# A change to a kernel

A Trainium2 kernel in raw Bass. Each change is traced through the code before it is run; then its result is given, and at the end why.

## The inputs

From the reference program:

~~~python
D_MODEL = 1024
BATCH = 1
SEQ = 2048
DEPTH = 1
DEC_BATCH = 8
DEC_SEQ = 8
PAST_LEN = 8192
PAGE_SIZE = 128
PLE_DIM = 256
NORM_EPS = 1e-6
GLA_HEADS = 4
GLA_DK = D_MODEL // 2 // GLA_HEADS
GLA_DV = D_MODEL // GLA_HEADS
GLA_KEY = GLA_HEADS * GLA_DK
GLA_VAL = GLA_HEADS * GLA_DV
GLA_LOWRANK = 16
GLA_TAU = 16.0
GLA_CHUNK = 64
DIL_GROUPS = ((128, 1), (512, 4), (2048, 16))
DIL_HEADS = 4
DIL_HD = 128
DIL_WIDTH = DIL_HEADS * DIL_HD
DIL_QKV = len(DIL_GROUPS) * DIL_WIDTH
IN_SPLITS = (GLA_KEY, GLA_KEY, GLA_VAL, GLA_VAL, GLA_LOWRANK,
             DIL_QKV, DIL_QKV, DIL_QKV, DIL_WIDTH, D_MODEL, D_MODEL)
IN_WIDTH = sum(IN_SPLITS)
kernel_name = "gla_dilated_window_gated_hybrid_step"
_drawn_inputs = setup_inputs
def setup_inputs(seed: int = 0) -> dict:
    key = jax.random.key(seed)
    ks = jax.random.split(key, 24)
    f32 = jnp.float32
    nrm = lambda k, shape, sc: jax.random.normal(k, shape, f32) * sc
    buf_len = [min(w, PAST_LEN) for (w, _) in DIL_GROUPS]
    return {
        "x_prompt": nrm(ks[0], (BATCH, SEQ, D_MODEL), 1.0),
        "x_sample": nrm(ks[1], (DEC_BATCH, DEC_SEQ, D_MODEL), 1.0),
        "state_gla": nrm(ks[2], (DEPTH, DEC_BATCH, GLA_HEADS, GLA_DK, GLA_DV), 1.0),
        "cache_kv_w128": nrm(ks[3], (DEPTH, DEC_BATCH, buf_len[0], 2, DIL_HEADS, DIL_HD), 1.0),
        "cache_kv_w512": nrm(ks[4], (DEPTH, DEC_BATCH, buf_len[1], 2, DIL_HEADS, DIL_HD), 1.0),
        "cache_kv_w2048": nrm(ks[5], (DEPTH, DEC_BATCH, buf_len[2], 2, DIL_HEADS, DIL_HD), 1.0),
        "p_prompt": nrm(ks[6], (DEPTH, BATCH, SEQ, PLE_DIM), 1.0),
        "p_sample": nrm(ks[7], (DEPTH, DEC_BATCH, DEC_SEQ, PLE_DIM), 1.0),
        "g_pre": 1.0 + nrm(ks[8], (DEPTH, D_MODEL), 0.02),
        "g_post": 1.0 + nrm(ks[9], (DEPTH, D_MODEL), 0.02),
        "w_in": nrm(ks[10], (DEPTH, D_MODEL, IN_WIDTH), D_MODEL ** -0.5),
        "w_gla_lr": nrm(ks[11], (DEPTH, GLA_LOWRANK, GLA_KEY), GLA_LOWRANK ** -0.5),
        "b_gla_lr": nrm(ks[12], (DEPTH, GLA_KEY), 0.02),
        "g_gla_norm": 1.0 + nrm(ks[13], (DEPTH, GLA_VAL), 0.02),
        "w_gla_branch": nrm(ks[14], (DEPTH, GLA_VAL, D_MODEL), GLA_VAL ** -0.5),
        "w_dil_branch": nrm(ks[15], (DEPTH, DIL_WIDTH, D_MODEL), DIL_WIDTH ** -0.5),
        "w_out": nrm(ks[16], (DEPTH, D_MODEL, D_MODEL), D_MODEL ** -0.5),
        "w_ple_proj": nrm(ks[17], (DEPTH, PLE_DIM, D_MODEL), PLE_DIM ** -0.5),
        "w_ple_gate": nrm(ks[18], (DEPTH, D_MODEL, D_MODEL), D_MODEL ** -0.5),
    }
def setup_inputs(seed=0):
    import zlib
    import numpy as np
    out = dict(_drawn_inputs(seed))
    spreads = {}
    factors = {'g_post': 4.255, 'b_gla_lr': 6.569, 'g_gla_norm': 4.157}
    for name, (base, spread) in spreads.items():
        noise = np.random.default_rng([zlib.crc32(name.encode()), seed]).standard_normal(out[name].shape)
        drawn = base * np.exp(spread * noise) if base else spread * noise
        out[name] = __import__('jax').numpy.asarray(drawn.astype(out[name].dtype))
    for name, factor in factors.items():
        out[name] = (out[name] * factor).astype(out[name].dtype)
    return out
~~~

## The kernel

This version passes the check below. Parts that the changes do not touch are left out, as marked.

~~~python
from contextlib import ExitStack
import math
import numpy as np
import concourse.bass as bass
from concourse import mybir
F32 = mybir.dt.float32
F16 = mybir.dt.float16
ALU = mybir.AluOpType
ACT = mybir.ActivationFunctionType
AX_X = mybir.AxisListType.X
P = 128
BANK = 512
D_MODEL = 1024
# ... lines 14 to 17 left out
TOKENS = SEQ + SAMPLES
TOKEN_TILES = -(-TOKENS // P)
K_TILES = D_MODEL // P
NORM_EPS = 1e-6
HEADS = 4
GLA_DK = 128
GLA_DV = 256
GLA_KEY = HEADS * GLA_DK
GLA_VAL = HEADS * GLA_DV
# ... lines 27 to 31 left out
WINDOWS = ((128, 1), (512, 4), (2048, 16))
GROUPS = len(WINDOWS)
SPAN = 128
# ... lines 35 to 37 left out
PLE = 256
# ... lines 39 to 49 left out
U_WIDTH = U_GB + D_MODEL
COLUMN_TILES = U_WIDTH // BANK
PIECE = 2
# ... lines 53 to 68 left out
        def sb(name, shape, dt=F32):
            return ctx.enter_context(nc.sbuf_tensor(prefix + name, shape, dt))
        def sem(name, start=START):
# ... lines 72 to 80 left out
    before = np.where(j >= i, 0.0, MASKED)
# ... lines 82 to 84 left out
    one = (np.arange(T)[:, None] <= np.arange(T)[None, :]).astype(np.float32)
    return np.tile(one, (1, HEADS))
def causal_quarters():
    one = np.zeros((P, P), np.float32)
    for at in range(0, P, QUAD):
# ... lines 90 to 96 left out
N_CACHE = len(CACHE_BLOCKS)
N_BLOCKS = N_CACHE + 1
NEW_KEYS = GROUPS * DEC_SEQ
# ... lines 100 to 103 left out
def sample_mask():
    mask = np.full((P, KEYS), MASKED, np.float32)
    for t in range(DEC_SEQ):
        one = np.full(KEYS, MASKED, np.float32)
        for n, (g, r) in enumerate(CACHE_BLOCKS):
            window, dil = WINDOWS[g]
            back = window + t - (np.arange(P) * dil + r)
            one[n * P:(n + 1) * P][(back % dil == 0) & (back <= window)] = 0.0
        for g, (window, dil) in enumerate(WINDOWS):
            back = t - np.arange(DEC_SEQ)
            one[N_CACHE * P + g * DEC_SEQ:][:DEC_SEQ][(back >= 0) & (back % dil == 0)] = 0.0
        mask[t::QUAD] = one
    return mask
# ... lines 117 to 122 stand in the diff
         + [U_GG, U_GG + BANK, U_DG, U_GA, U_GA + BANK, U_GB, U_GB + BANK])
TURNED = [U_GQ, U_GK] + [U_DQ + g * WIDTH for g in range(GROUPS)]
# ... lines 125 to 133 left out
CUT_SLOT, CUT_PERIOD = 170, 10
def wait(eng, sem, n):
    if n > 0:
        eng.wait_ge(sem, n)
class Inputs:
    GROUPS = [(BANK // P, P)] * (SEQ // BANK) + [(1, SAMPLES)]
    TILES = BANK // P
    def __init__(self, bind, bank, x_prompt, x_sample, g_pre, identity, xn_hi, xn_lo):
        sb, sem = bind
# ... lines 143 to 152 left out
        def one(x):
            return sem(f"in_{x}", start=0)
        self.g_loaded = one("g_loaded")
# ... lines 156 to 205 left out
    def scale(self, dve, i):
# ... lines 207 to 280 left out
class Gla:
    def __init__(self, core, bind, bank, U, UT, row0, C, halves, steps, period, state_in, state_out, L, w_lr, b_lr, causal, starts,
                 identity, OA, name):
        sb, sem = bind
# ... lines 285 to 318 left out
        def one(x):
            return sem(f"{name}_{x}", start=0)
# ... lines 321 to 357 left out
    def query(self, s, half):
# ... lines 359 to 399 left out
        c, at = divmod(r - 2 + p, p)
        if at == 0 and 1 <= c < self.steps:
            self.load(q, c)
        c, at = divmod(r - p - 1, p)
# ... lines 404 to 500 left out
    def vector(self, dve, r):
# ... lines 502 to 531 left out
        if prepare is not None:
# ... lines 533 to 545 left out
            scale = GLA_DK ** -0.5
# ... lines 547 to 564 left out
class SampleGla:
# ... lines 566 to 570 left out
        sb, sem = bind
# ... lines 572 to 597 left out
        def one(x):
            return sem(f"sample_{x}", start=0)
# ... lines 600 to 626 left out
        i, at = divmod(r - self.FIRST, 2)
# ... lines 628 to 714 left out
    def scalar(self, act, r):
# ... lines 716 to 730 left out
        if r == 3:
            act.wait_ge(self.k_end_turned, 1)
            act.wait_ge(self.qk_turned, 1)
            for s in range(self.SETS):
                act.activation(self.turn[:, s * HEADS:(s + 1) * HEADS, :].rearrange("p n c -> p (n c)"), self.KE[s][:, :],
                               ACT.Copy).then_inc(self.k_end_kept, 1)
        i = self.step(r)
        if i is not None:
# ... lines 739 to 742 left out
            act.activation(self.o[:, h * GLA_DV:(h + 1) * GLA_DV], self.O, ACT.Copy).then_inc(self.o_kept, 1)
# ... lines 744 to 781 left out
class Windows:
    STEPS = HEADS * BLOCKS
    def __init__(self, bind, bank, U, UT, mask_in, identity, OG):
# ... lines 785 to 790 stand in the diff
        self.result = [sb(f"result{s}", [P, BLOCKS, HD + 2]) for s in range(2)]
# ... lines 792 to 795 left out
        self.top = [sb(f"top{s}", [P, 1]) for s in range(2)]
        self.TURN, self.SCORE, self.TURNP, self.OUT = bank[0:4]
        def one(x):
            return sem(f"win_{x}", start=0)
        self.mask_loaded = one("mask_loaded")
        self.q_loaded = [one(f"q_loaded{s}") for s in range(2)]
# ... lines 802 to 806 left out
        self.scored = one("scored")
# ... lines 808 to 814 left out
    def moves(self, g):
        dil = WINDOWS[g][1]
# ... lines 817 to 820 left out
    def pieces(self, dram, tile, g):
        dil = WINDOWS[g][1]
# ... lines 823 to 827 left out
    def load(self, q, g, h):
        s, n = h % 2, g * HEADS + h
        wait(q, self.turned, (n - 1) * BLOCKS)
        at = U_DK + g * WIDTH + h * HD
        for src, dst in self.pieces(self.U[0:SEQ, at:at + HD], self.k[s][:, :, :], g):
            q.dma_start(dst, src).then_inc(self.k_loaded[s], 16)
        wait(q, self.scored, (n - 1) * BLOCKS)
        at = T_DQ + g * WIDTH + h * HD
        q.dma_start(self.qT[s][:, :], self.UT[at:at + HD, :]).then_inc(self.q_loaded[s], 16)
    def queries(self, h, b, dil):
        at = b // dil * dil * SPAN + b % dil
        return self.qT[h % 2][:, at:at + (SPAN - 1) * dil + 1:dil]
# ... lines 840 to 842 left out
        at = U_DV + g * WIDTH + h * HD
        for src, dst in self.pieces(self.U[0:SEQ, at:at + HD], self.v[s][:, :, :], g):
            q.dma_start(dst, src).then_inc(self.v_loaded[s], 16)
    def queue(self, q, g, r):
        if r == -6:
            if g == 0:
                q.dma_start(self.mask[:, :, :], self.mask_in.rearrange("p (a j) -> p a j", a=2)).then_inc(self.mask_loaded, 16)
            self.load(q, g, 0)
            self.load_v(q, g, 0)
        h, at = divmod(r - 6 + BLOCKS, BLOCKS)
# ... lines 853 to 855 left out
        h, at = divmod(r - 5 - BLOCKS, BLOCKS)
# ... lines 857 to 866 left out
    def at(self, g, i):
        h, b = divmod(i, BLOCKS)
        dil = WINDOWS[g][1]
        return g * self.STEPS + i, h, b, 0 if b >= dil else 1, dil
    def tensor(self, pe, g, r):
        if 0 <= r < self.STEPS:
# ... lines 873 to 875 left out
            wait(pe, self.turned_kept, n)
# ... lines 877 to 889 stand in the diff
            wait(pe, self.prob_kept, n)
# ... lines 891 to 893 left out
        if 4 <= r < self.STEPS + 4:
            n, h, b, a, dil = self.at(g, r - 4)
# ... lines 896 to 899 left out
            for i in range(a, 2):
                last = pe.matmul(self.OUT[:, :HD], self.probT[n % 2][:, i, :], self.v[h % 2][:, b - dil * (1 - i), :],
                                 start=(i == a), stop=(i == 1))
            last.then_inc(self.summed, 1)
    def scalar(self, act, g, r):
        if 0 <= r < self.STEPS:
# ... lines 906 to 911 stand in the diff
            act.wait_ge(self.top_ready, n + 1)
            wait(act, self.prob_turned, n - 1)
            result = self.result[h % 2]
            act.activation(self.prob[n % 2][:, a:, :], self.score[n % 2][:, a:, :], ACT.Exp, scale=SCALE,
                           bias=result[:, b, HD:HD + 1], accum_out=result[:, b, HD + 1:HD + 2]).then_inc(self.weighed, 1)
    def vector(self, dve, g, r):
        if 1 <= r < self.STEPS + 1:
            n, h, b, a, _ = self.at(g, r - 1)
            if n == 0:
                dve.wait_ge(self.mask_loaded, 16)
# ... lines 922 to 924 left out
            dve.wait_ge(self.scored, n + 1)
# ... lines 926 to 941 left out
class Samples:
    K_PIECES = [(0, 0, 1), (1, 0, 4), (2, 0, 4), (2, 4, 8)]
    def __init__(self, bind, bank, U, caches, mask_in, identity, OG):
        sb, sem = bind
# ... lines 946 to 957 left out
        self.top = sb("sw_top", [P, 1])
# ... lines 959 to 962 left out
        def one(x):
            return sem(f"sw_{x}", start=0)
        self.mask_loaded = one("mask_loaded")
        self.zeroed = one("zeroed")
        self.q_loaded = one("q_loaded")
# ... lines 968 to 991 left out
    def cached(self, c, part, p):
        g, low, high = self.K_PIECES[p]
        dil = WINDOWS[g][1]
# ... lines 995 to 1050 left out
    def keys(self, n):
        return (P, self.kc[:, n, :], self.vc[:, n, :]) if n < N_CACHE else (NEW_KEYS, self.kn[:, :], self.vn[:, :])
    def tensor(self, pe, r):
# ... lines 1054 to 1064 left out
        for n in self.turned(u):
# ... lines 1066 to 1070 left out
            keys, src, _ = self.keys(n)
# ... lines 1072 to 1092 left out
        for m in {9: (0, 1), 10: (2, 3)}.get(u, ()):
            pe.wait_ge(self.weighed, c + 1)
            wait(pe, self.p_kept, c * SCORE_BANKS + m - 1)
            for n in self.widths(m)[0]:
                keys = P if n < N_CACHE else NEW_KEYS
                last = pe.transpose(self.PT[m % 2][:keys, n % PER_BANK * P:(n % PER_BANK + 1) * P], self.prob[:, n * P:n * P + keys], self.identity[:, :])
            last.then_inc(self.p_turned, 1)
        if u == 12:
# ... lines 1101 to 1103 left out
            for n in range(N_BLOCKS):
                keys, _, src = self.keys(n)
# ... lines 1106 to 1109 left out
    def scalar(self, act, r):
# ... lines 1111 to 1113 left out
        for n in self.turned(u):
            act.wait_ge(self.k_turned, c * N_BLOCKS + n + 1)
            wait(act, self.block_scored, c * N_BLOCKS + n - 1)
            keys = P if n < N_CACHE else NEW_KEYS
            act.activation(self.kT[n % 2][:, :, :keys], self.KT[n % 2][:, :].rearrange("p (h k) -> p h k", h=HEADS)[:, :, :keys],
                           ACT.Copy).then_inc(self.k_kept, 1)
        if u == 8:
            act.wait_ge(self.top_ready, c + 1)
            result = self.result[c % 2]
            act.activation(self.prob[:, :], self.prob[:, :], ACT.Exp, scale=SCALE, bias=result[:, HD:HD + 1],
                           accum_out=result[:, HD + 1:HD + 2]).then_inc(self.weighed, 1)
# ... lines 1125 to 1131 stand in the diff
            return
        s = c % 2
# ... lines 1134 to 1136 left out
               .then_inc(self.q_kept, 1)
        for m in {2: (0,), 4: (1,), 6: (2,), 7: (3,)}.get(u, ()):
# ... lines 1139 to 1144 stand in the diff
            dve.tensor_tensor_reduce(self.prob[:, m * BANK:m * BANK + w], self.SC[m % 2][:, :w], self.mask[:, m * BANK:m * BANK + w],
                                     1.0, MASKED, ALU.add, ALU.max, self.tops[:, m:m + 1]).then_inc(self.masked, 1)
# ... lines 1147 to 1164 left out
class Cutter:
    def __init__(self, bind, weights, g_gla, cut_hi, cut_lo):
# ... lines 1167 to 1173 stand in the diff
        def one(x):
# ... lines 1175 to 1181 stand in the diff
    def at(self, r):
        i, u = divmod(r, CUT_PERIOD)
        return i if u == 0 and 0 <= i < len(self.slices) else None
    def gain(self, i):
# ... lines 1186 to 1196 stand in the diff
            sp.dma_start(self.cut_hi[:, i, :], self.hi[:, :]).then_inc(self.stored, 16)
            sp.dma_start(self.cut_lo[:, i, :], self.lo[:, :]).then_inc(self.stored, 16)
    def done(self, eng):
        wait(eng, self.stored, 32 * len(self.slices))
    def scalar(self, act, r):
        i = self.at(r)
# ... lines 1203 to 1216 stand in the diff
            pool.dma_start(self.gains[:, :], self.g_gla[0].rearrange("(k p) -> p k", p=P)).then_inc(self.gains_loaded, 16)
        pool.wait_ge(self.gains_loaded, 16)
# ... lines 1219 to 1221 left out
        self.sem, self.base = sem, base
# ... lines 1223 to 1225 left out
class Mix:
    TILES = TOKEN_TILES
    TURNS = TILES + 2
    LOAD_SLOT = SAMPLE_SLOT + DEC_BATCH * SAMPLE_PERIOD + 2
# ... lines 1230 to 1237 stand in the diff
        self.staged = staged
        self.U, self.OG, self.OA, self.x_prompt, self.x_sample, self.p_prompt, self.p_sample = U, OG, OA, x_prompt, x_sample, p_prompt, p_sample
        self.cut_hi, self.cut_lo, self.first, self.slices, self.g_post, self.identity = cut_hi, cut_lo, first, slices, g_post, identity
        self.y_prompt, self.y_sample = y_prompt, y_sample
        n_z = (GLA_VAL + WIDTH) // P
        self.split = sum(slices[name] for name in self.FIRST_LOADS)
        self.rest = sum(slices.values()) - self.split
        self.w_hi = [near("w_hi0", [P, self.split, D_MODEL], F16)]
        self.w_lo = [near("w_lo0", [P, self.split, D_MODEL], F16)]
# ... lines 1247 to 1256 left out
        self.peT = [[near(f"peT0{part}", [P, PLE // P, P], F16) for part in "hl"]]
# ... lines 1258 to 1267 left out
        self.G, self.A, self.B, self.C = bank[3:5], bank[5:7], [bank[7], bank[0]], bank[1:3]
        self.weights_loaded = {name: sem(f"weights_loaded_{name}") for name in first}
        self.g_loaded = sem("g_loaded")
# ... lines 1271 to 1309 left out
    def near_bytes(self):
# ... lines 1311 to 1325 stand in the diff
    def branch_bank(self, t):
# ... lines 1327 to 1332 stand in the diff
        return slice(t * P, t * P + self.rows(t))
    def prompt_or_sample(self, t, prompt, sample):
        return prompt[self.at(t), :] if t < self.TILES - 1 else sample.rearrange("b t d -> (b t) d")
    def load_early(self, sp, t):
        rows, at = self.rows(t), self.at(t)
# ... lines 1338 to 1342 left out
    def load_gates(self, sp, t):
        rows, at = self.rows(t), self.at(t)
        sp.dma_start(self.ga[t % 2][:rows, :], self.U[at, U_GA:U_GA + D_MODEL]).then_inc(self.gates_loaded.sem, 16)
        sp.dma_start(self.gb[:rows, :], self.U[at, U_GB:U_GB + D_MODEL]).then_inc(self.gates_loaded.sem, 16)
    def load_x(self, sp, t):
        after(sp, self.y_stored[t % 3], t // 3 * 16)
        sp.dma_start(self.x[t % 3][:self.rows(t), :], self.prompt_or_sample(t, self.x_prompt[0], self.x_sample)).then_inc(self.x_loaded[t % 3].sem, 16)
# ... lines 1350 to 1353 left out
        for part in range(2):
            sp.dma_start_transpose(self.zT[part][:, :, :rows], self.z_row[part][:rows, :]).then_inc(self.z_turned.sem, 16)
    def turn_pe(self, sp, t):
        rows = self.rows(t)
        after(sp, self.z_lo, 3 * (t + 1))
        after(sp, self.proj_made, t - 2)
        for part in range(2):
            sp.dma_start_transpose(self.peT[t % 3][part][:, :, :rows], self.pe_row[part][:rows, :]).then_inc(self.pe_turned.sem, 16)
    def turn_m(self, sp, t):
        rows = self.rows(t)
        after(sp, self.m_lo, t + 1)
        after(sp, self.out_made, t)
        for part in range(2):
            sp.dma_start_transpose(self.mT[part][:, :, :rows], self.m_row[part][:rows, :]).then_inc(self.m_turned.sem, 16)
    def turn_h(self, sp, t):
# ... lines 1369 to 1371 left out
        for part in range(2):
            sp.dma_start_transpose(self.hT[part][:, :, :rows], self.h_row[part][:rows, :]).then_inc(self.h_turned.sem, 16)
    def load_weights(self, q, name, tiles, cut):
        side, at = (0, self.first[name]) if name in self.FIRST_LOADS else (1, self.first[name] - self.split)
# ... lines 1376 to 1380 left out
    def queue_before(self, sp, slot, stores):
        if slot == self.LOAD_SLOT:
            stores.wait_tiles(sp, COLUMN_TILES - 4)
            self.load_early(sp, 0)
        for i, name in enumerate(self.FIRST_LOADS):
            if slot == self.LOAD_SLOT + 4 + 8 * i:
                self.load_weights(sp, name, self.w_hi, self.cut_hi)
                self.load_weights(sp, name, self.w_lo, self.cut_lo)
        if slot == self.TURN_SLOT + 1:
            self.turn_z(sp, 0)
            self.turn_pe(sp, 0)
            self.load_early(sp, 1)
            stores.wait_projected(sp, (COLUMN_TILES - 1) * TOKEN_TILES + 1)
# ... lines 1394 to 1417 stand in the diff
        if self.has(t + 2):
            self.load_early(sp, t + 2)
        if self.has(t + 1):
            after(sp, self.merged, t + 1)
            after(sp, self.m_lo, t)
# ... lines 1423 to 1428 stand in the diff
        for t in range(self.TURNS - 3, self.TILES):
            self.store(sp, t)
        for s in range(3):
            after(sp, self.y_stored[s], len(range(s, self.TILES, 3)) * 16)
# ... lines 1433 to 1435 left out
    def norm_a(self, pool, t):
        rows = self.rows(t)
        after(pool, self.mean_a_ready, (t + 1) * HEADS)
        apart(pool)
        pool.tensor_scalar(self.mean_a[:rows, :], self.mean_a[:rows, :], NORM_EPS, None, ALU.add).then_inc(self.guarded_a.sem, 1)
        after(pool, self.guarded_a, t + 1)
        after(pool, self.z_ready, t)
        pool.tensor_tensor(self.rstd_a[:rows, :], self.mean_a[:rows, :], self.power[:rows, :], ALU.pow).then_inc(self.rstd_a_ready.sem, 1)
    def norm_m(self, pool, t):
# ... lines 1445 to 1454 left out
        after(pool, self.m_step, t * 3 + 3)
# ... lines 1456 to 1462 stand in the diff
    def z_hi_half(self, act, t):
        rows = self.rows(t)
        after(act, self.z_ready, t + 1)
        after(act, self.z_turned, t * 32)
        act.activation(self.z_row[0][:rows, :GLA_VAL], self.oa[:rows, :, :].rearrange("p h c -> p (h c)"), ACT.Copy).then_inc(self.z_hi.sem, 1)
        act.activation(self.z_row[0][:rows, GLA_VAL:], self.dg[:rows, :, :].rearrange("p h c -> p (h c)"), ACT.Copy).then_inc(self.z_hi.sem, 1)
        after(act, self.pe_turned, t * 32)
        act.activation(self.pe_row[0][:rows, :], self.pe_in[:rows, :], ACT.Copy).then_inc(self.z_hi.sem, 1)
    def m_hi_half(self, act, t):
        rows = self.rows(t)
        after(act, self.merged, t + 1)
        after(act, self.m_turned, t * 32)
        act.activation(self.m_row[0][:rows, :], self.ga[t % 2][:rows, :], ACT.Copy).then_inc(self.m_hi.sem, 1)
    def h_hi_half(self, act, t):
# ... lines 1477 to 1479 left out
        act.activation(self.h_row[0][:rows, :], self.x[t % 3][:rows, :], ACT.Copy).then_inc(self.h_hi.sem, 1)
    def ask(self, act, t):
        rows = self.rows(t)
        after(act, self.share_asked, t + 1)
        act.activation(self.share[:rows, :, :], self.share[:rows, :, :], ACT.Exp).then_inc(self.share_made.sem, 1)
    def square_a(self, act, t):
        rows = self.rows(t)
        after(act, self.early_loaded, (t + 1) * 5 * 16)
        after(act, self.rstd_a_ready, t)
        for h in range(HEADS):
            act.activation(self.junk[:rows, :GLA_DV], self.oa[:rows, h, :], ACT.Square, scale=GLA_DV ** -0.5,
                           accum_out=self.mean_a[:rows, h:h + 1]).then_inc(self.mean_a_ready.sem, 1)
            after(act, self.mean_a_ready, t * HEADS + h + 1)
    def silu(self, act, t):
        rows = self.rows(t)
        act.activation(self.gg[:rows, :, :], self.gg[:rows, :, :], ACT.Silu).then_inc(self.silu_ready.sem, 1)
        act.activation(self.dg[:rows, :, :], self.dg[:rows, :, :], ACT.Silu).then_inc(self.silu_ready.sem, 1)
    def open_gates(self, act, t):
        rows = self.rows(t)
        after(act, self.gates_loaded, (t + 1) * 2 * 16)
        act.activation(self.ga[t % 2][:rows, :], self.ga[t % 2][:rows, :], ACT.Sigmoid).then_inc(self.gates_ready.sem, 1)
        act.activation(self.gb[:rows, :], self.gb[:rows, :], ACT.Sigmoid).then_inc(self.gates_ready.sem, 1)
# ... lines 1502 to 1509 left out
    def open_gate(self, act, t):
# ... lines 1511 to 1513 left out
        for n in range(2):
            act.activation(self.gate[:rows, n * BANK:(n + 1) * BANK], self.G[n][:rows, :], ACT.Sigmoid, scale=1.0 / W_SCALE).then_inc(self.gate_ready.sem, 1)
    def scalar_before(self, act, slot):
        if slot == self.PREPARE_SLOT:
            self.ask(act, 0)
            self.square_a(act, 0)
            self.silu(act, 0)
        if slot == self.TURN_SLOT:
# ... lines 1522 to 1542 stand in the diff
        if self.has(t - 1):
            self.square_out(act, t - 1)
            self.h_hi_half(act, t - 1)
        if self.has(t - 2):
            self.open_gate(act, t - 2)
    def z_lo_half(self, dve, t):
        rows = self.rows(t)
        for i, (part, whole) in enumerate(((slice(0, GLA_VAL), self.oa), (slice(GLA_VAL, GLA_VAL + WIDTH), self.dg))):
            after(dve, self.z_hi, 3 * t + i + 1)
            dve.tensor_tensor(self.z_row[1][:rows, part], whole[:rows, :, :].rearrange("p h c -> p (h c)"), self.z_row[0][:rows, part],
                              ALU.subtract).then_inc(self.z_lo.sem, 1)
        after(dve, self.z_hi, 3 * t + 3)
        dve.tensor_tensor(self.pe_row[1][:rows, :], self.pe_in[:rows, :], self.pe_row[0][:rows, :], ALU.subtract).then_inc(self.z_lo.sem, 1)
    def m_lo_half(self, dve, t):
        rows = self.rows(t)
        after(dve, self.m_hi, t + 1)
        dve.tensor_tensor(self.m_row[1][:rows, :], self.ga[t % 2][:rows, :], self.m_row[0][:rows, :], ALU.subtract).then_inc(self.m_lo.sem, 1)
    def h_lo_half(self, dve, t):
        rows = self.rows(t)
        after(dve, self.h_hi, t + 1)
        dve.tensor_tensor(self.h_row[1][:rows, :], self.x[t % 3][:rows, :], self.h_row[0][:rows, :], ALU.subtract).then_inc(self.h_lo.sem, 1)
    def weigh(self, dve, t):
        rows, base = self.rows(t), t * 2
        negmax = self.og[:rows, :, HD].rearrange("p (g h) -> p g h", h=HEADS)
        after(dve, self.early_loaded, (t + 1) * 5 * 16)
        dve.tensor_tensor(self.least[:rows, :], negmax[:, 0, :], negmax[:, 1, :], ALU.min).then_inc(self.prepare_step.sem, 1)
        after(dve, self.prepare_step, base + 1)
        dve.tensor_tensor(self.least[:rows, :], self.least[:rows, :], negmax[:, 2, :], ALU.min).then_inc(self.prepare_step.sem, 1)
        after(dve, self.prepare_step, base + 2)
        for g in range(GROUPS):
            last = dve.tensor_tensor(self.share[:rows, g, :], self.least[:rows, :], negmax[:, g, :], ALU.subtract)
        last.then_inc(self.share_asked.sem, 1)
    def combine(self, dve, t):
        rows, steps = self.rows(t), 8
        done = [0]
        def link(instruction):
            done[0] += 1
            instruction.then_inc(self.shared.sem, 1)
            after(dve, self.shared, t * steps + done[0])
        sums = self.og[:rows, :, HD + 1].rearrange("p (g h) -> p g h", h=HEADS)
        share, total = self.share, self.total
        after(dve, self.share_made, t + 1)
        link(dve.tensor_tensor(self.shareL[:rows, :, :], share[:rows, :, :], sums, ALU.mult))
        link(dve.tensor_tensor(total[:rows, :], self.shareL[:rows, 0, :], self.shareL[:rows, 1, :], ALU.add))
        link(dve.tensor_tensor(total[:rows, :], total[:rows, :], self.shareL[:rows, 2, :], ALU.add))
        link(dve.reciprocal(total[:rows, :], total[:rows, :]))
        for g in range(GROUPS):
            last = dve.tensor_tensor(share[:rows, g, :], share[:rows, g, :], total[:rows, :], ALU.mult)
        link(last)
        flat = share[:rows, :, :].rearrange("p g h -> p (g h)")
        link(dve.tensor_tensor(self.og[:rows, :, :HD], self.og[:rows, :, :HD], flat.unsqueeze(2).to_broadcast([rows, GROUPS * HEADS, HD]), ALU.mult))
        ob = self.og[:rows, 0:HEADS, :HD]
        link(dve.tensor_tensor(ob, ob, self.og[:rows, HEADS:2 * HEADS, :HD], ALU.add))
        link(dve.tensor_tensor(ob, ob, self.og[:rows, 2 * HEADS:3 * HEADS, :HD], ALU.add))
        assert done[0] == steps
    def make_z(self, dve, t):
        rows = self.rows(t)
        after(dve, self.silu_ready, (t + 1) * 2)
        dve.tensor_tensor(self.dg[:rows, :, :], self.og[:rows, 0:HEADS, :HD], self.dg[:rows, :, :], ALU.mult)
        after(dve, self.rstd_a_ready, t + 1)
        for h in range(HEADS):
            last = dve.scalar_tensor_tensor(out=self.oa[:rows, h, :], in0=self.oa[:rows, h, :], scalar=self.rstd_a[:rows, h:h + 1],
                                            in1=self.gg[:rows, h, :], op0=ALU.mult, op1=ALU.mult)
        last.then_inc(self.z_ready.sem, 1)
    def merge(self, dve, t):
        rows, ga, gb, B = self.rows(t), self.ga[t % 2], self.gb, self.branch_bank(t)
# ... lines 1609 to 1642 left out
    def vector_before(self, dve, slot):
        if slot == self.PREPARE_SLOT:
            self.weigh(dve, 0)
            self.combine(dve, 0)
            self.make_z(dve, 0)
        if slot == self.TURN_SLOT:
            self.z_lo_half(dve, 0)
        if slot == self.NEXT_SLOT:
# ... lines 1651 to 1667 stand in the diff
            self.merge(dve, t)
            self.m_lo_half(dve, t)
        if self.has(t - 1):
            self.add_out(dve, t - 1)
            self.h_lo_half(dve, t - 1)
    def product(self, pe, out, parts, name, rows):
        hi, lo = parts
        side, at = (0, self.first[name]) if name in self.FIRST_LOADS else (1, self.first[name] - self.split)
        w_hi, w_lo = self.w_hi[side], self.w_lo[side]
# ... lines 1677 to 1687 left out
    def branches(self, pe, t):
# ... lines 1689 to 1692 left out
        if t == 1:
            for e in range(2):
                pe.wait_ge(self.staged[e], COLUMN_TILES * TOKEN_TILES // 2)
        dil = [part[:, GLA_VAL // P:, :] for part in self.zT]
        self.product(pe, self.branch_bank(t), dil, "dil", self.rows(t)).then_inc(self.y_made.sem, 1)
    def tensor(self, pe, t):
# ... lines 1699 to 1701 left out
        if self.has(t - 1):
            after(pe, self.m_turned, t * 32)
            after(pe, self.out_scaled, t - 1)
            self.product(pe, self.C, self.mT, "out", rows(t - 1)).then_inc(self.out_made.sem, 1)
        if self.has(t - 2):
            after(pe, self.h_turned, (t - 1) * 32)
            after(pe, self.gate_ready, (t - 2) * 2)
            self.product(pe, self.G, self.hT, "gate", rows(t - 2)).then_inc(self.gate_made.sem, 1)
# ... lines 1710 to 1712 left out
            self.product(pe, self.B, self.peT[(t - 2) % 3], "proj", rows(t - 2)).then_inc(self.proj_made.sem, 1)
def run_layer(core, a, U, UT, L, OG, OA, cut_hi, cut_lo, weights, first, slices, outs):
# ... lines 1715 to 1718 left out
    with ExitStack() as ctx:
        sb, sem, banks = core.bind(ctx)
        identity = sb("identity", [P, P])
        bank = banks("out")
        out, side = bank[0:3], bank[3:8]
# ... lines 1724 to 1734 stand in the diff
        with ExitStack() as region:
            samples = Samples((core.bind(region)[0], sem), side, U, caches, a["sample_mask"], identity, OG)
# ... lines 1737 to 1759 left out
        def later(name):
            signal, base = next(left, None) or (sem(f"mix_{name}", start=0), 0)
            return Later(signal, base)
        with ExitStack() as region:
            near = core.bind(region, "mix_")[0]
            with ExitStack() as beyond:
                far = core.bind(beyond, "mix_")[0]
                mix = Mix(near, later, bank, U, OG, OA, a["x_prompt"], a["x_sample"], a["p_prompt"], a["p_sample"], cut_hi, cut_lo, first, slices,
                          a["g_post"], identity, *outs[:2], staged)
# ... lines 1769 to 1774 stand in the diff
        ones_ready = sem("ones_ready", start=0)
# ... lines 1776 to 1782 left out
        out_ready = [sem(f"out_ready{e}", start=0) for e in range(2)]
# ... lines 1784 to 1801 left out
        def side_queue(q, slot):
            if slot == GLA_SLOT - 6:
                q.wait_ge(lowrank_stored, (CHUNKS + 1) * 16)
                q.wait_ge(inputs.turned, len(inputs.GROUPS) * K_TILES)
# ... lines 1806 to 1823 left out
        def _(sp):
# ... lines 1825 to 1837 left out
            for q in range(COLUMN_TILES * TILE_SLOTS):
                m, half = divmod(q, SLOTS)
                n, t = divmod(m, TOKEN_TILES)
                e, j = m % 2, m // 2
# ... lines 1842 to 1847 stand in the diff
                        group, block = divmod(t, BANK // P)
                        row = TURNED.index(ORDER[n]) * BANK + block * P
                        sp.dma_start(UT[row:row + P, group * BANK:(group + 1) * BANK], stage[e][j % 2][:, :]).then_inc(stored[e][j % 2], 16)
                    elif ROWS[t] == P:
                        sp.dma_start(U[t * P:(t + 1) * P, ORDER[n]:ORDER[n] + BANK], stage[e][j % 2][:, :]).then_inc(stored[e][j % 2], 16)
# ... lines 1853 to 1857 left out
                if q == LOWRANK_SLOT + 4:
                    sp.wait_ge(glr_kept, CHUNKS + 1)
                    for c in range(CHUNKS):
                        sp.dma_start(L[:, c * BANK:(c + 1) * BANK], lowrank[c * QUAD:c * QUAD + LOWRANK + 1, :]).then_inc(lowrank_stored, 16)
                    sp.dma_start(L[:, SEQ:TOKENS], lowrank_last[:, :]).then_inc(lowrank_stored, 16)
                cutter.queue(sp, q - CUT_SLOT)
                if q == mix.LOAD_SLOT:
# ... lines 1865 to 1873 stand in the diff
                mix.queue(sp, t)
            mix.queue_end(sp)
        @block.gpsimd
        def _(pool):
# ... lines 1878 to 1900 left out
            for q in range(ALL_SLOTS):
                n, at = divmod(q, TILE_SLOTS)
                if n >= 1 and at % 8 == 6 and pieces:
                    pool.wait_ge(lo_ready, min((n + 1) * PIECES + at // 8 + 1, COLUMN_TILES * PIECES))
# ... lines 1905 to 1912 left out
                if q == mix.LOAD_SLOT:
                    samples.done(pool)
                    mix.pool_start(pool)
                if q == mix.PREPARE_SLOT:
# ... lines 1917 to 1922 stand in the diff
            pool.wait_ge(copied, SHIFTS + 4 * GROUPS * 16)
        def cut_hi_piece(act, i):
            n, p = divmod(i, PIECES)
            act.wait_ge(raw_loaded[i % RAW], (i // RAW + 1) * 16)
            if n >= 2:
                last = (n - 1) * TOKEN_TILES - 1
                act.wait_ge(out_ready[last % 2], last // 2 + 1)
            act.activation(w_hi[n % 2][:, p * PIECE:(p + 1) * PIECE, :], raw[i % RAW][:, :, :], ACT.Copy, scale=W_SCALE).then_inc(hi_ready, 1)
# ... lines 1931 to 1936 left out
        def move_out(eng, m, write):
            t = m % TOKEN_TILES
            e, j = m % 2, m // 2
            eng.wait_ge(out_ready[e], j + 1)
# ... lines 1941 to 1944 left out
        def _(act):
# ... lines 1946 to 1953 left out
            for q in range(ALL_SLOTS):
                m, half = divmod(q, SLOTS)
# ... lines 1956 to 1963 left out
                if q == LOWRANK_SLOT:
                    act.wait_ge(glr_loaded, 16)
                    act.activation(glr_hi[:, :, :], glr[:, :, :], ACT.Copy, scale=W_SCALE).then_inc(glr_cut, 1)
# ... lines 1967 to 1969 left out
                    windows.scalar(act, g, q - WINDOW_SLOTS[g])
# ... lines 1971 to 1977 stand in the diff
        def _(dve):
            inputs.scale(dve, 0)
            for i in range(RAW):
                cut_lo_piece(dve, i)
            for i in range(K_TILES):
# ... lines 1983 to 1985 left out
            for q in range(ALL_SLOTS):
                m, half = divmod(q, SLOTS)
# ... lines 1988 to 2016 left out
                if q == SAMPLE_SLOT - 2:
                    windows.done(dve)
# ... lines 2019 to 2025 stand in the diff
        @block.tensor
        def _(pe):
            pe.wait_ge(inputs.identity_ready, 1)
            for i in range(K_TILES):
                inputs.turn(pe, 0, i)
            for q in range(ALL_SLOTS):
                m, half = divmod(q, SLOTS)
                n, t = divmod(m, TOKEN_TILES)
                if n < COLUMN_TILES:
                    if t == 0:
                        pe.wait_ge(lo_ready, n * PIECES + (half + 1) * PIECES // SLOTS)
                    if n == 0 and t % inputs.TILES == 0:
                        inputs.wait_half(pe, t // inputs.TILES, half)
# ... lines 2039 to 2054 left out
                    if half == 1:
                        last.then_inc(out_ready[m % 2], 1)
                inputs.tensor(pe, q)
                if q == LOWRANK_SLOT + 2:
                    pe.wait_ge(glr_cut, 2)
                    pe.wait_ge(inputs.lo_ready, len(inputs.GROUPS) * K_TILES)
# ... lines 2061 to 2076 left out
def build(nc, a, outs):
# ... lines 2078 to 2081 left out
    U = nc.dram_tensor("U", (TOKENS, U_WIDTH), F32).ap()
    UT = nc.dram_tensor("UT", (len(TURNED) * BANK, SEQ), F32).ap()
    OG = nc.dram_tensor("OG", (TOKENS, GROUPS, HEADS * (HD + 2)), F32).ap()
    OA = nc.dram_tensor("OA", (TOKENS, GLA_VAL), F32).ap()
    L = nc.dram_tensor("L", (LOWRANK + 1, TOKENS), F32).ap()
    cut_hi = nc.dram_tensor("CUT_HI", (P, sum(slices.values()), D_MODEL), F16).ap()
    cut_lo = nc.dram_tensor("CUT_LO", (P, sum(slices.values()), D_MODEL), F16).ap()
# ... lines 2089 to 2112 left out
~~~

## The check

Each version is built for the chip and then run in the instruction-level simulator with its race detector on. The run must end, and the outputs must be finite and agree with the reference within bounds. A version can fail by a data race, a semaphore race, a deadlock, NaN or inf, wrong values, a read of memory that it has not written, or a refusal by the build. The simulator fills memory that was never written with NaN and refuses most reads of bytes that still belong to an earlier tile.

## Change 1, to the kernel above

~~~diff
--- before.py
+++ after.py
@@ -117,6 +117,7 @@
 SLOTS = 2
 TILE_SLOTS = TOKEN_TILES * SLOTS
 SIDE_BYTES = 95552
+SOON_BYTES = 2 * PIECE * BANK * 4 + 2 * K_TILES * BANK * 2
 ALIGN = 32
 ORDER = ([U_GQ, U_GK, U_GV, U_GV + BANK]
          + [column + g * WIDTH for g in range(GROUPS) for column in (U_DQ, U_DK, U_DV)]
@@ -785,6 +786,7 @@
         sb, sem = bind
         self.U, self.UT, self.mask_in, self.identity, self.OG = U, UT, mask_in, identity, OG
         self.qT = [sb(f"qT{s}", [P, SEQ]) for s in range(2)]
+        self.query = [sb(f"query{s}", [P, SPAN]) for s in range(2)]
         self.k = [sb(f"k{s}", [P, BLOCKS, HD]) for s in range(2)]
         self.v = [sb(f"v{s}", [P, BLOCKS, HD]) for s in range(2)]
         self.kT = sb("kT", [P, BLOCKS, P])
@@ -877,13 +879,13 @@
             pe.transpose(self.TURN[:, 0:P], self.k[h % 2][:, b, :], self.identity[:, :]).then_inc(self.turned, 1)
         if 1 <= r < self.STEPS + 1:
             n, h, b, a, dil = self.at(g, r - 1)
-            if b == 0:
+            if dil == 1 and b == 0:
                 pe.wait_ge(self.q_loaded[h % 2], 16 * ((g * HEADS + h) // 2 + 1))
             pe.wait_ge(self.turned_kept, n + 1)
             wait(pe, self.masked, n)
             keys = self.kT[:, b - dil:b + 1:dil, :] if a == 0 else self.kT[:, b:b + 1, :]
             out = self.SCORE[:, a * P:2 * P].rearrange("p (a j) -> p a j", j=P)
-            pe.matmul(out, self.queries(h, b, dil), keys, start=True, stop=True).then_inc(self.scored, 1)
+            pe.matmul(out, self.queries(h, b, dil) if dil == 1 else self.query[n % 2][:, :], keys, start=True, stop=True).then_inc(self.scored, 1)
         if 3 <= r < self.STEPS + 3:
             n, h, b, a, dil = self.at(g, r - 3)
             pe.wait_ge(self.weighed, n + 1)
@@ -906,6 +908,10 @@
             n, h, b, _, dil = self.at(g, r)
             act.wait_ge(self.turned, n + 1)
             wait(act, self.scored, n - 1)
+            if dil > 1:
+                if b == 0:
+                    act.wait_ge(self.q_loaded[h % 2], 16 * ((g * HEADS + h) // 2 + 1))
+                act.activation(self.query[n % 2][:, :], self.queries(h, b, dil), ACT.Copy)
             act.activation(self.kT[:, b, :], self.TURN[:, 0:P], ACT.Copy).then_inc(self.turned_kept, 1)
         if 2 <= r < self.STEPS + 2:
             n, h, b, a, _ = self.at(g, r - 2)
@@ -1125,7 +1131,6 @@
     def start(self, dve):
         dve.memset(self.qT[:, :, :], 0.0).then_inc(self.zeroed, 1)
         dve.wait_ge(self.zeroed, 1)
-        dve.wait_ge(self.mask_loaded, 16)
     def vector(self, dve, r):
         c, u = divmod(r, SAMPLE_PERIOD)
         if not 0 <= c < DEC_BATCH:
@@ -1139,6 +1144,7 @@
             blocks, w = self.widths(m)
             dve.wait_ge(self.block_scored, c * N_BLOCKS + blocks[-1] + 1)
             if m == 0:
+                dve.wait_ge(self.mask_loaded, 16)
                 wait(dve, self.o_stored[s], c // 2 * HEADS * 16)
                 wait(dve, self.p_turned, c * SCORE_BANKS)
             apart(dve)
@@ -1167,7 +1173,7 @@
         sb, sem = bind
         self.g_gla, self.cut_hi, self.cut_lo = g_gla, cut_hi, cut_lo
         self.slices = [(name, w[0].rearrange("(k p) n -> p k n", p=P), k) for name, w in weights for k in range(w.shape[1] // P)]
-        self.raw = sb("cut_raw", [P, D_MODEL])
+        self.raw = [sb(f"cut_raw{s}", [P, D_MODEL]) for s in range(2)]
         self.hi = sb("cut_hi", [P, D_MODEL], F16)
         self.lo = sb("cut_lo", [P, D_MODEL], F16)
         self.gains = sb("cut_gains", [P, GLA_VAL // P])
@@ -1175,7 +1181,7 @@
             return sem(f"cut_{x}", start=0)
         self.gains_loaded = one("gains_loaded")
         self.gains_ready = one("gains_ready")
-        self.loaded = one("loaded")
+        self.loaded = [one(f"loaded{s}") for s in range(2)]
         self.hi_cut = one("hi_cut")
         self.lo_cut = one("lo_cut")
         self.stored = one("stored")
@@ -1186,11 +1192,11 @@
         name, _, k = self.slices[i]
         return self.gains[:, k:k + 1] if name == "gla" else W_SCALE
     def queue(self, sp, r):
-        i = self.at(r + 5)
+        i = self.at(r + CUT_PERIOD + 5)
         if i is not None:
-            wait(sp, self.lo_cut, i)
+            wait(sp, self.lo_cut, i - 1)
             _, view, k = self.slices[i]
-            sp.dma_start(self.raw[:, :], view[:, k, :]).then_inc(self.loaded, 16)
+            sp.dma_start(self.raw[i % 2][:, :], view[:, k, :]).then_inc(self.loaded[i % 2], 16)
         i = self.at(r - 1)
         if i is not None:
             sp.wait_ge(self.lo_cut, i + 1)
@@ -1203,14 +1209,14 @@
         if i is not None:
             if i == 0:
                 act.wait_ge(self.gains_ready, 1)
-            act.wait_ge(self.loaded, 16 * (i + 1))
+            act.wait_ge(self.loaded[i % 2], 16 * (i // 2 + 1))
             wait(act, self.stored, 32 * i)
-            act.activation(self.hi[:, :], self.raw[:, :], ACT.Copy, scale=self.gain(i)).then_inc(self.hi_cut, 1)
+            act.activation(self.hi[:, :], self.raw[i % 2][:, :], ACT.Copy, scale=self.gain(i)).then_inc(self.hi_cut, 1)
     def vector(self, dve, r):
         i = self.at(r)
         if i is not None:
             dve.wait_ge(self.hi_cut, i + 1)
-            dve.scalar_tensor_tensor(out=self.lo[:, :], in0=self.raw[:, :], scalar=self.gain(i), in1=self.hi[:, :],
+            dve.scalar_tensor_tensor(out=self.lo[:, :], in0=self.raw[i % 2][:, :], scalar=self.gain(i), in1=self.hi[:, :],
                                      op0=ALU.mult, op1=ALU.subtract).then_inc(self.lo_cut, 1)
     def start(self, pool):
         with pool.bass.allow_non_contiguous_dma(reason="gains, once"):
@@ -1230,8 +1236,10 @@
     PREPARE_SLOT = LOAD_SLOT + 12
     TURN_SLOT = PREPARE_SLOT + 4
     PRODUCT_SLOT = TURN_SLOT + 6
-    NEXT_SLOT = PRODUCT_SLOT + 2
-    MERGE_SLOT = NEXT_SLOT + 4
+    NEXT_SLOT = PRODUCT_SLOT
+    MERGE_SLOT = NEXT_SLOT + 3
+    THIRD_SLOT = MERGE_SLOT + 4
+    BEFORE = 3
     FIRST_LOADS, LAST_LOADS = ("gla", "dil"), ("out", "gate", "proj")
     def __init__(self, near, sem, bank, U, OG, OA, x_prompt, x_sample, p_prompt, p_sample, cut_hi, cut_lo, first, slices, g_post, identity,
                  y_prompt, y_sample, staged):
@@ -1311,15 +1319,20 @@
         flat = [self.og, self.oa, self.gg, self.dg, self.pe_in, *self.ga, self.gb, *self.zT, *self.z_row, *self.pe_row, *self.peT[0], self.junk, self.power,
                 self.least, self.share, self.shareL, self.total, self.mean_a, self.rstd_a, self.mean_m, self.rstd_m, *self.w_hi, *self.w_lo]
         return sum(-(-math.prod(tile.shape[1:]) * (2 if tile.dtype == F16 else 4) // ALIGN) * ALIGN for tile in flat)
+    def place_soon(self, soon):
+        self.m_row = [soon(f"m_row{part}", [P, D_MODEL], F16) for part in "hl"]
+        self.mT = [soon(f"mT{part}", [P, K_TILES, P], F16) for part in "hl"]
+        self.h_row = [soon(f"h_row{part}", [P, D_MODEL], F16) for part in "hl"]
+        self.hT = [soon(f"hT{part}", [P, K_TILES, P], F16) for part in "hl"]
+        self.peT += [[soon(f"peT{s}{part}", [P, PLE // P, P], F16) for part in "hl"] for s in range(1, 3)]
+        self.g_post_sb = soon("g_post_sb", [P, D_MODEL])
+        used = [*self.m_row, *self.mT, *self.h_row, *self.hT, *sum(self.peT[1:], [])]
+        taken = sum(math.prod(tile.shape[1:]) * 2 for tile in used) + D_MODEL * 4
+        assert taken < SOON_BYTES
+        soon("rest", [P, (SOON_BYTES - taken) // 4])
     def place(self, far):
         self.w_hi.append(far("w_hi1", [P, self.rest, D_MODEL], F16))
         self.w_lo.append(far("w_lo1", [P, self.rest, D_MODEL], F16))
-        self.mT = [far(f"mT{part}", [P, K_TILES, P], F16) for part in "hl"]
-        self.hT = [far(f"hT{part}", [P, K_TILES, P], F16) for part in "hl"]
-        self.m_row = [far(f"m_row{part}", [P, D_MODEL], F16) for part in "hl"]
-        self.h_row = [far(f"h_row{part}", [P, D_MODEL], F16) for part in "hl"]
-        self.peT += [[far(f"peT{s}{part}", [P, PLE // P, P], F16) for part in "hl"] for s in range(1, 3)]
-        self.g_post_sb = far("g_post_sb", [P, D_MODEL])
         self.scaled = far("scaled", [P, D_MODEL])
         self.gate = far("gate", [P, D_MODEL])
         self.x = [far(f"x{s}", [P, D_MODEL]) for s in range(3)]
@@ -1327,6 +1340,8 @@
         return self.G if t == 0 else self.B
     def has(self, tile):
         return 0 <= tile < self.TILES
+    def later(self, tile):
+        return self.BEFORE <= tile < self.TILES
     def rows(self, t):
         return P if t < self.TILES - 1 else SAMPLES
     def at(self, t):
@@ -1394,24 +1409,29 @@
             self.load_gates(sp, 0)
         if slot == self.MERGE_SLOT + 1:
             self.turn_z(sp, 1)
+            self.turn_pe(sp, 1)
             self.load_early(sp, 2)
             stores.wait_projected(sp, (COLUMN_TILES - 1) * TOKEN_TILES + 2)
             after(sp, self.merged, 1)
             self.load_gates(sp, 1)
+        if slot == self.MERGE_SLOT + 2:
+            self.turn_m(sp, 0)
+            sp.dma_start(self.g_post_sb[:, :], self.g_post.to_broadcast([P, D_MODEL])).then_inc(self.g_loaded.sem, 16)
     def queue_weights(self, sp):
         self.load_weights(sp, "out", self.w_hi, self.cut_hi)
         self.load_weights(sp, "out", self.w_lo, self.cut_lo)
-        self.turn_m(sp, 0)
-        self.load_x(sp, 0)
-        sp.dma_start(self.g_post_sb[:, :], self.g_post.to_broadcast([P, D_MODEL])).then_inc(self.g_loaded.sem, 16)
+    def queue_last_weights(self, sp):
         for name in ("gate", "proj"):
             self.load_weights(sp, name, self.w_hi, self.cut_hi)
             self.load_weights(sp, name, self.w_lo, self.cut_lo)
     def queue(self, sp, t):
         if t >= 3:
             self.store(sp, t - 3)
+        if t == 1:
+            self.load_x(sp, 0)
+        elif self.has(t):
+            self.turn_pe(sp, t)
         if self.has(t):
-            self.turn_pe(sp, t)
             self.load_x(sp, t)
         if self.has(t + 1):
             self.turn_z(sp, t + 1)
@@ -1423,6 +1443,8 @@
             self.load_gates(sp, t + 1)
         if self.has(t):
             self.turn_m(sp, t)
+        if t == 1:
+            self.queue_last_weights(sp)
         if self.has(t - 1):
             self.turn_h(sp, t - 1)
     def queue_end(self, sp):
@@ -1456,7 +1478,7 @@
         apart(pool)
         pool.tensor_scalar(rstd[:rows, :], rstd[:rows, :], 1.0 / W_SCALE, None, ALU.mult).then_inc(self.rstd_m_ready.sem, 1)
     def pool(self, pool, t):
-        if self.has(t + 1):
+        if self.later(t + 1):
             self.norm_a(pool, t + 1)
         if self.has(t - 1):
             self.norm_m(pool, t - 1)
@@ -1522,21 +1544,25 @@
             self.z_hi_half(act, 0)
         if slot == self.NEXT_SLOT:
             self.ask(act, 1)
-            self.open_gates(act, 0)
             self.square_a(act, 1)
             self.silu(act, 1)
+            self.z_hi_half(act, 1)
+            self.open_gates(act, 0)
         if slot == self.MERGE_SLOT:
-            self.z_hi_half(act, 1)
+            self.m_hi_half(act, 0)
+        if slot == self.THIRD_SLOT:
+            self.ask(act, 2)
+            self.square_a(act, 2)
+            self.silu(act, 2)
+            self.z_hi_half(act, 2)
     def scalar(self, act, t):
-        if self.has(t + 1):
+        if self.later(t + 1):
             self.ask(act, t + 1)
         if self.has(t):
             self.open_gates(act, t)
-        if self.has(t + 1):
+        if self.later(t + 1):
             self.square_a(act, t + 1)
-        if self.has(t + 1):
             self.silu(act, t + 1)
-        if self.has(t + 1):
             self.z_hi_half(act, t + 1)
         if self.has(t):
             self.m_hi_half(act, t)
@@ -1651,17 +1677,22 @@
             self.weigh(dve, 1)
             self.combine(dve, 1)
             self.make_z(dve, 1)
+            self.z_lo_half(dve, 1)
         if slot == self.MERGE_SLOT:
-            self.z_lo_half(dve, 1)
             self.merge(dve, 0)
+            self.m_lo_half(dve, 0)
+        if slot == self.THIRD_SLOT:
+            self.weigh(dve, 2)
+            self.combine(dve, 2)
+            self.make_z(dve, 2)
+            self.z_lo_half(dve, 2)
     def vector(self, dve, t):
-        if self.has(t + 1):
+        if self.later(t + 1):
             self.weigh(dve, t + 1)
         if self.has(t - 3):
             self.add_ple(dve, t - 3)
-        if self.has(t + 1):
+        if self.later(t + 1):
             self.combine(dve, t + 1)
-        if self.has(t + 1):
             self.make_z(dve, t + 1)
             self.z_lo_half(dve, t + 1)
         if self.has(t):
@@ -1724,11 +1755,10 @@
         with ExitStack() as region:
             sb = core.bind(region)[0]
             sb("side", [P, SIDE_BYTES // 4])
+            raw = [sb(f"raw{s}", [P, PIECE, BANK]) for s in range(2)]
+            w_hi, w_lo = zip(*[[sb(f"w_{part}{s}", [P, K_TILES, BANK], F16) for part in ("hi", "lo")] for s in range(2)])
             xn_hi = sb("xn_hi", [P, K_TILES, TOKENS], F16)
             xn_lo = sb("xn_lo", [P, K_TILES, TOKENS], F16)
-            raw = [sb(f"raw{s}", [P, PIECE, BANK]) for s in range(2)]
-            w_hi = [sb(f"w_hi{s}", [P, K_TILES, BANK], F16) for s in range(2)]
-            w_lo = [sb(f"w_lo{s}", [P, K_TILES, BANK], F16) for s in range(2)]
             stage = [[sb(f"stage{e}{s}", [P, BANK]) for s in range(2)] for e in range(2)]
         raw_loaded = [sem(f"raw_loaded{s}", start=0) for s in range(2)]
         w_view = a["w_in"][0].rearrange("(k p) n -> p k n", p=P)
@@ -1769,6 +1799,7 @@
                 assert mix.near_bytes() <= SIDE_BYTES
                 if mix.near_bytes() < SIDE_BYTES:
                     far("side", [P, (SIDE_BYTES - mix.near_bytes()) // 4])
+                mix.place_soon(far)
                 mix.place(far)
         glr_loaded = sem("glr_loaded", start=0)
         lowrank_stored = sem("lowrank_stored", start=0)
@@ -1842,6 +1873,10 @@
                 p = cut_at(n, t, half)
                 if p is not None:
                     load_raw(sp, PIECES * (n + 1) + p + RAW)
+                if m == COLUMN_TILES * TOKEN_TILES - 1 and half == 1:
+                    for i in range(2):
+                        sp.wait_ge(out_ready[i], COLUMN_TILES * TOKEN_TILES // 2)
+                    mix.queue_weights(sp)
                 if half == 1:
                     sp.wait_ge(staged[e], j + 1)
                     if ROWS[t] == P and ORDER[n] in TURNED:
@@ -1865,9 +1900,6 @@
                     samples.done(sp)
                     cutter.done(sp)
                 mix.queue_before(sp, q, stores)
-            for e in range(2):
-                sp.wait_ge(out_ready[e], COLUMN_TILES * TOKEN_TILES // 2)
-            mix.queue_weights(sp)
             stores.wait_tiles(sp, COLUMN_TILES)
             sp.wait_ge(empty_stored, 16)
             for t in range(1, mix.TURNS):
@@ -1917,6 +1949,8 @@
                     mix.norm_a(pool, 0)
                 if q == mix.NEXT_SLOT:
                     mix.norm_a(pool, 1)
+                if q == mix.THIRD_SLOT:
+                    mix.norm_a(pool, 2)
             assert not pieces
             for t in range(1, mix.TURNS):
                 mix.pool(pool, t)
@@ -1971,7 +2005,6 @@
                 sample_gla.scalar(act, q - GLA_SAMPLE_SLOT)
                 samples.scalar(act, q - SAMPLE_SLOT)
                 mix.scalar_before(act, q)
-            mix.m_hi_half(act, 0)
             for t in range(1, mix.TURNS):
                 mix.scalar(act, t)
         @block.vector
@@ -2019,7 +2052,6 @@
                     samples.start(dve)
                 samples.vector(dve, q - SAMPLE_SLOT)
                 mix.vector_before(dve, q)
-            mix.m_lo_half(dve, 0)
             for t in range(1, mix.TURNS):
                 mix.vector(dve, t)
             mix.add_ple(dve, mix.TILES - 1)
~~~

### Trace

1. The hunks, in order.
- `SOON_BYTES` is new.
- `Windows` gains `query[0..1]`, [128,128] F32. For `dil > 1` ACT copies the strided queries there and PE reads them; the `q_loaded` wait moves to ACT.
- `Samples`: the `mask_loaded` wait moves from `start` to `m == 0`.
- `Cutter`: `raw` and `loaded` are doubled, and loads come one period earlier.
- `Mix` slots: `NEXT_SLOT`, `MERGE_SLOT`, new `THIRD_SLOT`, `BEFORE = 3`.
- `place_soon` allocates `m_row`, `mT`, `h_row`, `hT`, `peT[1..2]`, `g_post_sb` and a pad `rest`; `place` keeps `w_hi1`, `w_lo1`, `scaled`, `gate`, `x[0..2]`.
- SP, Pool, ACT and DVE `Mix` schedules: tiles 1 and 2 are prepared in slots, and `m_hi_half(0)`, `m_lo_half(0)`, `turn_m(0)` move earlier.
- Projection region: `raw`, then hi0, lo0, hi1, lo1, then `xn_*`, then `stage`.
- `queue_weights` moves to the last slot; gate and proj weights load in `queue` at t = 1.

2. `query`. ACT waits `scored` at n-1 and then writes `query[n % 2]`. At n = 2 of a dilated group, in group-relative terms, the last reader of that slot is matmul n-2, which makes `scored` n-1. The reuse is ordered. The copy has no increment, and the `kT` copy behind it increments `turned_kept`. The Trainium skill (PSUM page) states that ScalarE's queue is strict FIFO, so the later completion covers the earlier copy. PE waits `turned_kept >= n + 1` before reading. Closed.

3. `qT` reuse. `load` waits `scored` at (n-1)*16. A dilated score follows the ACT read of `qT` through `turned_kept`, so that count also covers the new reader. ACT's wait at b = 0 is 16*((g*4+h)//2+1): for g = 1, h = 0 it is 48, the third load into slot 0, because heads 0 and 2 of group 0 were the first two. Right.

4. `Samples` mask. The visible mask reader is `tensor_tensor_reduce`. For c = 0 its first use is m = 0, directly after the new wait; m = 1..3 follow on the same engine. Closed.

5. `Cutter`. `at(r + 15)` gives load i at r = 10i-15, so i = 0 is at q = 155. Load i waits `lo_cut` i-1, the completion of cut i-2, the last user of `raw[i % 2]`; its ACT reader precedes through `hi_cut`. Cut i waits `loaded[i % 2]` at 16*(i//2+1): 16, 16, 32, 32 for i = 0..3. With 8+4+8+8+2 = 30 slices, the last, i = 29, waits 240, and slot 1 receives 15 loads. Load i at 10i-15 comes after cut i-2 at 10i-20. No cycle. Which tile held these bytes before q = 155 is in left-out lines.

6. Slots. Old `MERGE_SLOT + 1` was TURN+13. Now MERGE is TURN+9, SP acts at TURN+10 and TURN+11, and `THIRD_SLOT` is TURN+13, no later than the old last slot. Tile 2 at THIRD needs `early_loaded` 240, and `load_early(sp, 2)` is issued at TURN+10. `z_hi_half(2)` needs `pe_turned` 64, met by `turn_pe` 0 and 1, both in slots. In `queue`, t = 1 runs `load_x(0)` and t >= 2 runs `turn_pe(t)`, so each tile is turned once. No missing trip.

7. Does `m_hi_half(0)` block the merge? ACT opens gates 0 at NEXT and waits `merged` 1 at MERGE. DVE runs `merge(0)` and then waits `m_hi` 1. SP turns afterwards at MERGE+2. The chain runs PE, DVE, ACT, DVE, SP with no way back.

8. Which old bytes does the early area cover? `SOON_BYTES` = 2*2*512*4 + 2*8*512*2 = 8192 + 16384 = 24576, which is `raw[0..1]`, hi0 and lo0. Column n = 19 uses weight slot 1, and slot 0 was last read at n = 18. `m_hi_half(0)` is behind `merged` and thus behind PE's products, issued after column 18. `m_row` and `mT` fill the first 8192 bytes, old `raw`, whose cuts PE awaited through `lo_ready`. The overlay is sound on the printed lines.

9. Inside the area: `m_row` 4096, `mT` 4096, `h_row` 4096, `hT` 4096, four `peT` of 512 = 2048, `g_post_sb` 4096. `taken` = 22528 < 24576, so the assertion holds. `rest` takes the remaining 2048 bytes as 512 floats. Those bytes are new, since the old `place` had no pad. Does the mix region still fit?

10. Region after the side area, in bytes per partition. `self.rest` = 30-12 = 18 slices.
- soon area: 24576
- `w_hi1`: 18*1024*2 = 36864
- `w_lo1`: 36864
- `scaled`: 4096
- `gate`: 4096
- `x[0..2]`: 12288

The sum is 118784. The old list was 73728 + 22528 + 20480 = 116736. The projection region is `raw` 8192, `w_*` 32768, `xn_*` 2*8*2112*2 = 67584 and `stage` 8192, also 116736, and the reorder does not change it.

11. Underneath, near tiles plus the "side" filler are brought to `SIDE_BYTES` = 95552, and `identity`, allocated in the outer context, holds 512.
- old: 95552 + 116736 + 512 = 212800
- new: 95552 + 118784 + 512 = 214848

The Trainium skill (SBUF page) gives 224 KiB active less 16 KiB of descriptor scratch, about 208 KiB usable: 229376 - 16384 = 212992. The old sum leaves 192 bytes. The new sum is 1856 over, and any other persistent tile in left-out lines only adds to it.

12. Could some tile in that sum be released first? Near tiles live in `region`; `far` binds in `beyond`, nested inside it, and `identity` is in the enclosing `ctx`. `place_soon(far)` and `place(far)` allocate from one stack, so `x2` sits on top of everything. `near_bytes() <= SIDE_BYTES` only bounds the lower part, and `taken < SOON_BYTES` does not look at the total. Nothing shrinks to pay for the 2048 pad bytes.

13. Remaining places. `queue_weights` at q = 679 waits both `out_ready` at 170 = 340/2, so every projection matmul has ended before hi1, lo1 and `xn_*` are overwritten. `x0` now spans 106496 to 110592 and meets `stage`, which starts at 108544; `load_x(0)` has moved behind `stores.wait_tiles(sp, COLUMN_TILES)`, so it is ordered. gate and proj load after `queue_weights`, before the first "gate" product at t = 2. The side-region growth (1024 bytes in `Windows`, 4096 in `Cutter`) cannot be summed from the printed lines.

14. Weighing. The semaphore counts and overlays close. The fault found is space: the pad that aligns `w_hi1` with hi1 raises the mix region by 2048 bytes where 192 were free. It does not depend on schedule and is met at allocation, before any simulation. The remaining doubt is the exact usable limit, which the skill gives as approximate. The forecast is a refusal by the build for lack of SBUF space.

Verdict before the run: the build refuses it (chance of passing: 14 in 100).

### Result

The version was refused by the build.

~~~text
AssertionError: ran out of SBUF while allocating tensor mix_x2 (dt.float32[128, 1024]); need 4096B, have 2080B (base=227264, top=229344)
  line 2121, in build: run_layer(Core(nc), a, U, UT, L, OG, OA, cut_hi, cut_lo, weights, first, slices, outs)
  line 1803, in run_layer: mix.place(far)
  line 1338, in place: self.x = [far(f"x{s}", [P, D_MODEL]) for s in range(3)]
  line 70, in sb: return ctx.enter_context(nc.sbuf_tensor(prefix + name, shape, dt))
~~~

## Trying a fix

Steps 9 to 12 found it. The message's `mix_x2` is `x[2]`; 4096B needed against 2080B leaves it 2016 short, which the 2048 bytes of `soon("rest", ...)` cover. The pad holds no data, so it goes.

~~~diff
--- before.py
+++ after.py
@@ -1330,5 +1330,4 @@
         taken = sum(math.prod(tile.shape[1:]) * 2 for tile in used) + D_MODEL * 4
         assert taken < SOON_BYTES
-        soon("rest", [P, (SOON_BYTES - taken) // 4])
     def place(self, far):
         self.w_hi.append(far("w_hi1", [P, self.rest, D_MODEL], F16))
~~~

Without the pad `x2` starts at 225216 and has 4128 bytes, 32 to spare. `w_hi1` now begins inside the last 2048 bytes of lo0, but `queue_weights` waits both `out_ready` counts at 170, after every reader. `x0` ends at 108544, where `stage` begins. The remaining risk is a second fault hidden by the refusal: the regrown side region, the doubled cutter buffers or the earlier tile schedule, whose waits are partly left out. Chance of passing: 77 in 100.

The patched version passed the check.

The run confirms that giving back the pad's bytes lets the version build and pass; the patched version was not run on a chip. The patch cures the fault. It gives up only the alignment of `w_hi1` with old hi1: `w_hi1` now starts where the last 2048 bytes of lo0 start. The unchanged assertion on `taken` still does not bound the whole stack. No run tested the cutter, window or earlier-schedule hunks alone, so none of them is proven by itself.

## Why change 1 failed

The deciding rule is that each tensor must fit between the allocator's base and top, which comes from the message; the Trainium skill's SBUF page gives only about 208 KiB usable. Before the change `place` allocated the same `Mix` tiles with no pad, so the stack ended just below the top. Nothing else guarded it: neither assertion on `near_bytes()` or `taken` bounds the total.

On a chip. The build refuses this version, so no program exists and nothing reaches a chip.

The trace in hindsight. The forecast was right. Steps 9 to 12 decided it.

Step 11 is false in "The old sum leaves 192 bytes" and "1856 over": by the message, 32 bytes were free and the new list is 2016 over. With the scratch counted at 16384, its sum missed 128 bytes, and the top is 32 below 229376. Step 14 repeats the slip in "where 192 were free".

The doubt of step 14 about the exact limit is settled at 229344. Step 13 left the side-region sum open. The printed lines still do not give it, but the patched version keeps that growth and passed the check. Step 5 left the earlier owner of the cutter's bytes to left-out lines; the patched version keeps that hunk. Step 2 infers completion from strict FIFO; the check raised no objection to it. The trace named no second fault, and the run showed none.

To carry over. When a change moves tiles into a fixed-size area and pads the remainder, add the pad to the whole live stack and compare it with the free bytes; an assertion that the tiles fit the area does not bound the total.
